# A change to a kernel

A Trainium2 kernel in Tile for eight cores. Each change is traced through the code before it is run; then its result is given, and at the end why.

## The inputs

From the reference program:

~~~python
D_MODEL = 1024
BATCH = 1
SEQ = 256
DEPTH = 2
GRID_W = 64
CTX_LEN = 256
N_MIXERS = 2
RET_HEADS = 4
RET_QK_DIM = D_MODEL // RET_HEADS
RET_V_DIM = 2 * D_MODEL // RET_HEADS
RET_CHUNK = 128
NAT_HEAD_DIM = 32
NAT_HEADS = D_MODEL // NAT_HEAD_DIM
NAT_WIN_ROWS = 8
NAT_WIN_COLS = 16
MLP_HIDDEN = 4 * D_MODEL
ROPE_BASE = 10000.0
LN_EPS = 1e-5
DN_ALPHA = (2.0 * DEPTH) ** 0.25
DN_BETA = (8.0 * DEPTH) ** -0.25
N_RET_LAYERS = (DEPTH + 1) // 2
N_NAT_LAYERS = DEPTH // 2
kernel_name = 'hybrid_retention_natten_dit'
_drawn_inputs = setup_float32
def setup_float32(seed: int = 0) -> dict:
    key = jax.random.key(0)
    ks = jax.random.split(key, 17)
    f32 = jnp.float32
    def nrm(k, shape, scale):
        return jax.random.normal(k, shape, f32) * scale
    qk_w = RET_HEADS * RET_QK_DIM
    v_w = RET_HEADS * RET_V_DIM
    base_decay = jnp.log(-jnp.log(1.0 - 2.0 ** (-5.0 - jnp.arange(RET_HEADS, dtype=f32))))
    return {
        'x': nrm(ks[0], (BATCH, SEQ, D_MODEL), 1.0),
        'c': nrm(ks[1], (BATCH, D_MODEL), 1.0),
        'ctx': nrm(ks[2], (BATCH, CTX_LEN, D_MODEL), 1.0),
        'c_ctx': nrm(ks[3], (D_MODEL,), 1.0),
        'ada_w': nrm(ks[4], (DEPTH, D_MODEL, 6 * D_MODEL), 0.5 * D_MODEL ** -0.5),
        'ada_b': nrm(ks[5], (DEPTH, 6 * D_MODEL), 0.02),
        'ret_w_in': nrm(ks[6], (N_RET_LAYERS, D_MODEL, 2 * qk_w + 2 * v_w), D_MODEL ** -0.5),
        'ret_w_o': nrm(ks[7], (N_RET_LAYERS, v_w, D_MODEL), DN_BETA * v_w ** -0.5),
        'ret_decay': base_decay + nrm(ks[8], (N_RET_LAYERS, 2, RET_HEADS), 0.1),
        'nat_w_in': nrm(ks[9], (N_NAT_LAYERS, D_MODEL, 3 * D_MODEL), D_MODEL ** -0.5),
        'nat_w_o': nrm(ks[10], (N_NAT_LAYERS, D_MODEL, D_MODEL), DN_BETA * D_MODEL ** -0.5),
        'nat_rpb': nrm(ks[11], (N_NAT_LAYERS, NAT_HEADS, 2 * NAT_WIN_ROWS - 1, 2 * NAT_WIN_COLS - 1), 0.1),
        'mlp_w1': nrm(ks[12], (DEPTH, D_MODEL, MLP_HIDDEN), D_MODEL ** -0.5),
        'mlp_w2': nrm(ks[13], (DEPTH, MLP_HIDDEN, D_MODEL), DN_BETA * MLP_HIDDEN ** -0.5),
        'ln_g': 1.0 + nrm(ks[14], (DEPTH, 2, D_MODEL), 0.02),
        'ln_b': nrm(ks[15], (DEPTH, 2, D_MODEL), 0.02),
    }
def setup_float32(seed=0):
    import zlib
    import numpy as np
    out = dict(_drawn_inputs(seed))
    spreads = {}
    factors = {'ada_b': 3.274, 'nat_rpb': 64.0}
    for name, (base, spread) in spreads.items():
        noise = np.random.default_rng([zlib.crc32(name.encode()), seed]).standard_normal(out[name].shape)
        drawn = base * np.exp(spread * noise) if base else spread * noise
        out[name] = jnp.asarray(drawn.astype(out[name].dtype))
    for name, factor in factors.items():
        out[name] = (out[name] * factor).astype(out[name].dtype)
    return out
def setup_inputs():
    return {k: jnp.asarray(v).astype(jnp.bfloat16) for k, v in setup_float32(0).items()}
~~~

## The kernel

This version passes the check below. Parts that the changes do not touch are left out, as marked.

~~~python
import numpy as np
import ml_dtypes
from concourse import mybir, bass
from concourse.libnrt import PhysicalAddress
BF = mybir.dt.bfloat16
F32 = mybir.dt.float32
ALU = mybir.AluOpType
ACT = mybir.ActivationFunctionType
AX = mybir.AxisListType
GROUPS = [list(range(8))]
ALPHA = (2.0 * 2) ** 0.25
EPS = 1e-5
# ... lines 13 to 42 left out
def _f32_consts():
# ... lines 44 to 46 left out
    hm = (p[:, None] // 32 == np.arange(4)[None, :]) * (32 ** -0.5)
    return np.concatenate([diff, hm, same * (0.25 / 256.0), ALPHA * np.eye(128)], 1).astype(np.float32)
# ... lines 49 to 55 left out
def kernel(tc, ins, outs):
    import contextlib
    nc = tc.nc
    pid = nc.sync.partition_id()
    pid_a = nc.scalar.partition_id()
    jj = pid % 2
    hh = pid // 2
# ... lines 63 to 67 left out
    with contextlib.ExitStack() as es:
        cst = es.enter_context(tc.sbuf_pool(name="cst", bufs=1))
# ... lines 70 to 76 left out
            return psp.tile(shape, dt, name=nm, tag="bank")
        def after(dma, dep):
            tc.add_manual_dep(dma.ins, dep.ins.name, mybir.DependencyInfo(mybir.DependencyClass.Sync, mybir.DependencyReason.DATA), reason="pace")
            return dma
        V, S_, P_, T_ = nc.vector, nc.scalar, nc.gpsimd, nc.tensor
        wz = cst.tile([128, 512], BF, name="wz")
        V.memset(wz[:], 0.0)
        wbank = wps.tile([128, 512], F32, name="wbank")
# ... lines 85 to 98 stand in the diff
        ab0a = cst.tile([128, 2], BF, name="ab0a")
        S_.dma_start(out=ab0a[:], in_=ins["ada_b"][0][bass.ds(pid_a * 256, 256)].rearrange("(b p) -> p b", p=128))
        cid = cst.tile([128, 128], BF, name="cid")
        S_.dma_start(out=cid[:], in_=bfc[:, 0:128])
        ident = cid[:]
        cb = cst.tile([128, 992], BF, name="cb")
        flip = cb[:, 544:672]
        neg = cb[:, 672:736].unsqueeze(1).broadcast_to([128, 4, 64])
        xown = act.tile([128, 2, 1024], BF, name="xown", tag="t4c")
        nc.sync.dma_start(out=xown[:, 0], in_=ins["x"][0][bass.ds(jj * 128, 128), :])
        nc.sync.dma_start(out=xown[:, 1], in_=ins["ctx"][0][bass.ds(jj * 128, 128), :])
        win = ins["ret_w_in"][0].rearrange("(k p) n -> p k n", p=128)
        wqk = wts.tile([128, 8, 2, 256], BF, name="wqk", tag="wqk")
        def load_wk(i):
            return nc.sync.dma_start(out=wqk[:, 4 * i:4 * i + 4, 1], in_=win[:, 4 * i:4 * i + 4, bass.ds(hh * 256 + 1024, 256)])
        load_wk(0)
        th = cst.tile([128, 2, 8], F32, name="th")
        S_.activation(th[:], cvec[:], ACT.Exp, scale=-1.0)
        V.tensor_scalar(out=th[:], in0=th[:], scalar1=1.0, scalar2=None, op0=ALU.add)
        V.reciprocal(th[:], th[:])
        scv = cst.tile([128, 8, 2], BF, name="scv")
        V.tensor_tensor(out=scv[:].rearrange("p k v -> p v k"), in0=th[:], in1=cvec[:], op=ALU.mult)
        fc = cst.tile([128, 388], F32, name="fc")
        diff, hm, blk, aid = fc[:, 0:128], fc[:, 128:132], fc[:, 132:260], fc[:, 260:388]
        dec = cst.tile([128, 2], BF, name="dec")
        S_.dma_start(out=dec[:], in_=ins["ret_decay"][0].rearrange("a b -> b a").broadcast_to([128, 2]))
        def ada_mm(w, nb):
            ps = bank([128, nb, 2], nm="ps_ada")
            for b in range(nb):
                for k in range(8):
                    T_.matmul(ps[:, b], lhsT=w[:, k, 128 * b:128 * b + 128], rhs=scv[:, k], start=(k == 0), stop=(k == 7))
            return ps
        def ada_send(ps, ab, nb, nm, st):
            mine = cst.tile([128, 2, nb], F32, name=f"mm{nm}")
            ev = V.tensor_tensor(out=mine[:], in0=ps[:].rearrange("p b v -> p v b"), in1=ab.unsqueeze(1).broadcast_to([128, 2, nb]), op=ALU.add)
            full = cst.tile([128, 2, 8, nb], F32, name=f"mf{nm}")
# ... lines 135 to 139 left out
        warm(11)
        ps = ada_mm(aw0a, 2)
# ... lines 142 to 147 left out
        told = cc.remote_sem_update_broadcast(passed).ins
        ij = cst.tile([64, 12, 2, 4, 16], BF, name="ij")
        for j in range(2):
            P_.tensor_copy(ij[:, :, j], ident[0:64, 0:48].rearrange("p (g c) -> p g c", c=4).unsqueeze(3).broadcast_to([64, 12, 4, 16]))
        after(load_wk(1), ev0)
        nc.sync.dma_start(out=wqk[:, :, 0], in_=win[:, :, bass.ds(hh * 256, 256)])
        wv = wts.tile([128, 8, 512], BF, name="wv", tag="wv")
        nc.sync.dma_start(out=wv[:], in_=win[:, :, bass.ds(hh * 512 + 2048, 512)])
        rope = cst.tile([128, 257], F32, name="rope")
        nc.sync.dma_start(out=rope[:], in_=ropec[bass.ds(jj * 128, 128), :])
        nc.sync.dma_start(out=fc[:, 0:132], in_=f32c[:, 0:132])
        wg = wts.tile([128, 8, 512], BF, name="wg", tag="wg")
        nc.sync.dma_start(out=wg[:], in_=win[:, :, bass.ds(hh * 512 + 4096, 512)])
        cosT = rope[:, 0:128].rearrange("p (r f) -> p r f", r=2).unsqueeze(2).broadcast_to([128, 2, 2, 64])
        sinT = rope[:, 128:256].rearrange("p (r f) -> p r f", r=2).unsqueeze(2).broadcast_to([128, 2, 2, 64])
        J = rope[:, 256:257]
        aw0b = wts.tile([128, 8, 512], BF, name="aw0b", tag="aw1")
        ab0b = cst.tile([128, 4], BF, name="ab0b")
        xT = act.tile([128, 2, 8, 128], BF, name="xT", tag="t4a")
        hT0 = act.tile([128, 2, 8, 128], BF, name="hT0", tag="t4b")
        for s in range(2):
            pt = bank([128, 8, 128], BF, nm="ps_xT")
            for k in range(8):
                T_.transpose(pt[:, k], xown[:, s, 128 * k:128 * k + 128], ident)
# ... lines 172 to 177 left out
        S_.dma_start(out=ab0b[:], in_=ins["ada_b"][0][bass.ds(pid_a * 512 + 2048, 512)].rearrange("(b p) -> p b", p=128))
        warm(4)
        op1 = cst.tile([128, 2, 8], F32, name="op1")
        V.tensor_scalar(out=op1[:], in0=mod0[:, :, 8:16], scalar1=1.0, scalar2=None, op0=ALU.add)
# ... lines 182 to 238 left out
        def rope_lat(ps, i):
            pv = ps[:].rearrange("p (r x f) -> p r x f", r=2, x=2)
# ... lines 241 to 243 left out
            first = V.tensor_tensor(out=ra, in0=pv, in1=cosT, op=ALU.mult)
            V.tensor_tensor(out=rb, in0=pv, in1=sinT, op=ALU.mult)
            V.tensor_tensor(out=ov[:, :, 0], in0=ra[:, :, 0], in1=rb[:, :, 1], op=ALU.subtract)
            V.tensor_tensor(out=ov[:, :, 1], in0=ra[:, :, 1], in1=rb[:, :, 0], op=ALU.add)
            return first
        def qk_tr(i, s):
            pt = bank([128, 2, 128], BF, nm="ps_qkT")
            for d in range(2):
                T_.transpose(pt[:, d], qkb[:, s, i, 128 * d:128 * d + 128], ident)
            V.tensor_copy((kT if i else qT)[:, :, s], pt[:])
        psk = proj(0, wqk[:, :, 1], 256)
        ps = proj(1, wqk[:, :, 1], 256)
        S_.activation(qkb[:, 1, 1], ps[:], ACT.Copy)
        psq = proj(0, wqk[:, :, 0], 256)
        ps = proj(1, wqk[:, :, 0], 256)
        S_.copy(qkb[:, 1, 0], ps[:])
        rope_lat(psk, 1)
        rope_lat(psq, 0)
        ps = proj(0, wv[:])
        S_.copy(vv[:, 0], ps[:])
# ... lines 264 to 266 left out
        ps = proj(1, wv[:])
        evkv = V.tensor_copy(vv[:, 1], ps[:])
        for arm in tc.SwitchCoreId([mybir.EngineType.Pool], n=128):
            pa = PhysicalAddress.from_phys(arm.pa.phys ^ 1)
            cc.remote_dma(kvp[:], kv[:], remote_sem=arrived, pid=pa.pnc, routing_id=arm.pa.rid, dma_engine_mask=0xFFFF)
# ... lines 272 to 278 left out
        def silu_gate(ps):
            tg = tmp.tile([128, 512], F32, name="tg")
            S_.activation(tg[:], ps[:], ACT.Exp, scale=-1.0)
            S_.activation(tg[:], tg[:], ACT.Ln, bias=1.0)
            S_.activation(tg[:], tg[:], ACT.Exp, scale=-1.0)
            return tg, ps
        def silu_mul(s, t):
            V.tensor_tensor(out=sg[:, s], in0=t[0][:], in1=t[1][:], op=ALU.mult)
# ... lines 287 to 289 left out
        after(nc.sync.dma_start(out=cb[:, 128:992], in_=bfc[:, 128:992]), evkv)
        nc.sync.dma_start(out=fc[:, 132:388], in_=f32c[:, 132:388])
        xr = act.tile([128, 2, 256], BF, name="xr")
        for s in range(2):
            for j in range(2):
                v = ins[("x", "ctx")[s]][0][bass.ds(pid * 16 + 128 * j, 16), :]
                nc.sync.dma_start(out=xr[64 * j:64 * j + 64, s], in_=v.rearrange("t (c f) -> c t f", c=4))
        wo = wts.tile([128, 4, 1024], BF, name="wo", tag="wo")
        after(nc.sync.dma_start(out=wo[:], in_=ins["ret_w_o"][0].rearrange("(e p) n -> p e n", p=128)), ev0b)
        lng = cst.tile([128, 4, 256], BF, name="lng")
        lnb = cst.tile([128, 4, 256], BF, name="lnb")
        for n in range(4):
            for t_, nm in ((lng, "ln_g"), (lnb, "ln_b")):
                v = ins[nm].rearrange("a b (c f) -> c (a b) f", c=4)
                P_.dma_start(out=t_[0:64, n], in_=v[:, n].unsqueeze(1).broadcast_to([4, 16, 256]))
        for t_ in (lng, lnb):
            P_.dma_start(out=t_[64:128], in_=t_[0:64])
        w1, w2 = [], []
        def load_w1(l, dep=None):
            w = wts.tile([128, 8, 512], BF, name=f"w1_{l}", tag=("w10", "wqk")[l])
            d = nc.sync.dma_start(out=w[:], in_=ins["mlp_w1"][l].rearrange("(k p) n -> p k n", p=128))
            if dep is not None:
                after(d, dep)
            w1.append(w)
        def load_w2(l, dep=None):
            w = wts.tile([128, 4, 1024], BF, name=f"w2_{l}", tag=("w20", "wv")[l])
            d = nc.sync.dma_start(out=w[:], in_=ins["mlp_w2"][l].rearrange("(e p) n -> p e n", p=128))
            if dep is not None:
# ... lines 318 to 327 stand in the diff
            nc.sync.dma_start(out=pad[16 * r:16 * r + 16, 48:79], in_=ins["nat_rpb"][0][:, 7 - r:11 - r, :])
        nc.sync.dma_start(out=pad_dram[:, :], in_=pad[:])
        def mod_rows(l, parts, gates):
            mb = cst.tile([128, 64], BF, name=f"modbf{l}")
            for o, a in parts:
                V.tensor_copy(mb[:, o:o + 16].rearrange("p (n u c) -> p n c u", n=2, u=2), a.rearrange("p (n c u) -> p n c u", n=2, u=2))
            o, a = gates
            V.tensor_copy(mb[:, o:64].rearrange("p (v n i) -> p v n i", n=2, i=8), a)
            return mb
        def mod_rows2(l, mb):
            pt = bank([64, 128], BF, nm="ps_modT")
            T_.transpose(pt[:], mb[:], ident)
            rows = cst.tile([64, 128], BF, name=f"modrows{l}")
            V.tensor_copy(rows[:], pt[:])
            return rows
        def row_pair(rows, x):
            ps = bank([128, 2, 2, 128], nm="ps_rows")
            for n in range(2):
# ... lines 346 to 359 stand in the diff
        def sel_c(c):
            o = 368 + 48 - 16 * c
            return cb[:, o:o + 128]
        class Block:
            def __init__(self, st, *dsts):
                self.ctx = tc.collective(replica_groups=GROUPS, shared_outs=[d[:] for d in dsts], sems=len(dsts), stream=st)
                self.cc = self.ctx.__enter__()
                self.dsts, self.n = dsts, 0
            def send(self, src, out=None, **kw):
                dst, sem = self.dsts[self.n], self.cc.sems[self.n]
                self.n += 1
                i = self.cc.remote_dma_broadcast_einops(dst[:] if out is None else out(dst), src, remote_sem=sem, **kw)
                self.cc.wait_inc(sem, i, acquire=[dst[:]])
                if self.n == len(self.dsts):
                    self.ctx.__exit__(None, None, None)
                return dst
            def a2a(self, src):
                return self.send(src, rearrange="R (S t) f -> S (R t) f", sizes={"S": 8, "t": 16})
            def gather(self, src):
                return self.send(src, out=lambda d: d[:].rearrange("p r j c t -> p r (j c t)"), repeat="R p f -> S p R f")
        def rc_tile(nm, tag):
            return act.tile([128, 1024], BF, name=f"rc{nm}", tag=tag)
        def hT_tile(nm, tag):
            return [act.tile([128, 8, 2, 4, 16], BF, name=f"hT{nm}{u}", tag=f"{tag}{u}") for u in "ab"]
        def rstd_chain(out, var):
            S_.activation(out, var, ACT.Ln, bias=epsc[:])
            S_.activation(out, out, ACT.Exp, scale=-0.5)
        S = act.tile([128, 2, 3, 128], BF, name="S")
        def scores(o, kt):
            ps = bank([128, 3, 128], nm="ps_s")
            for d in range(2):
                T_.matmul(ps[:, 0], lhsT=kt[:, d, 0], rhs=qT[:, d, 0], start=(d == 0), stop=(d == 1))
            for d in range(2):
                T_.matmul(ps[:, 1:3].rearrange("p a b -> p (a b)"), lhsT=kt[:, d, 1], rhs=qT[:, d].rearrange("p a b -> p (a b)"), start=(d == 0), stop=(d == 1))
            V.scalar_tensor_tensor(out=S[:, o, 0:2], in0=ps[:, 0:2], scalar=1.0 / 16.0, in1=msk[:, o], op0=ALU.mult, op1=ALU.mult)
            V.scalar_tensor_tensor(out=S[:, o, 2], in0=ps[:, 2], scalar=1.0 / 16.0, in1=msk[:, o, 0], op0=ALU.mult, op1=ALU.mult)
# ... lines 396 to 398 left out
        xb = Block(1, rc_tile("c0", "rcB0"), *hT_tile("c0", "hTc0"), rc_tile("c1", "rcB1"), *hT_tile("c1", "hTc1"))
        mb0 = mod_rows(0, [(0, mod0b[:, 0, 8:24]), (16, mod0b[:, 1, 8:24])], (32, m0v[:, :, 0::3]))
        class LN:
# ... lines 402 to 405 left out
            def begin(self):
                self.ps = bank([128, 256], nm="ps_red")
                if self.bf:
                    T_.matmul(self.ps[:], lhsT=cb[:, 736:864], rhs=self.ax, start=True, stop=False)
                    T_.matmul(self.ps[:], lhsT=cb[:, 864:992], rhs=self.ax, start=False, stop=False)
                else:
                    T_.matmul(self.ps[:], lhsT=aid, rhs=self.ax, start=True, stop=False)
            def add(self, rc, sel, last):
                for c in range(4):
                    T_.matmul(self.ps[:], lhsT=sel(c), rhs=rc[:, 256 * c:256 * c + 256], start=False, stop=(last and c == 3))
            def s1(self):
                self.mv = [act.tile([128, 1], F32, name=f"mv{self.nm}{i}") for i in range(2)]
                V.tensor_reduce(out=self.mv[0][:], in_=self.ps[:], axis=AX.X, op=ALU.add)
                sq = tmp.tile([128, 256], BF, name="sqs")
                S_.activation(sq[:], self.ps[:], ACT.Square, accum_out=self.mv[1][:])
            def s2(self):
                self.pm = bank([128, 2], nm="ps_st")
                for i in range(2):
                    T_.matmul(self.pm[:, i:i + 1], lhsT=blk, rhs=self.mv[i][:], start=True, stop=True)
            def s3(self):
                tot = act.tile([128, 4], F32, name=f"tot{self.nm}")
                V.tensor_scalar(out=tot[:, 2:3], in0=self.pm[:, 0:1], scalar1=self.pm[:, 0:1], scalar2=self.pm[:, 1:2], op0=ALU.mult, op1=ALU.subtract)
                V.tensor_scalar(out=tot[:, 2:3], in0=tot[:, 2:3], scalar1=-1.0, scalar2=0.0, op0=ALU.mult, op1=ALU.max)
                rstd_chain(tot[:, 3:4], tot[:, 2:3])
                self.tot = tot
            def n1(self, A):
                self.t_ = tmp.tile([128, 256], F32, name="lnt")
# ... lines 433 to 445 left out
            def tr(self):
                self.pt = [bank([128, 128], BF, nm="ps_hT") for u in range(2)]
                for u in range(2):
                    T_.transpose(self.pt[u][:], self.hb[:, 128 * u:128 * u + 128], ident)
            def send(self, block):
                hT = []
                for u in range(2):
                    hs = act.tile([128, 128], BF, name=f"hs{self.nm}{u}")
                    self.ev = V.tensor_copy(hs[:], self.pt[u][:])
                    hT.append(block.gather(hs[:]))
                return hT
        onT, rst, on, omv = [], [], [], []
        def o_stats(s):
# ... lines 459 to 462 left out
            omv.append(mv)
            r_ = act.tile([128, 1], F32, name=f"orstd{s}")
            rstd_chain(r_[:], mv[:, 1:2])
            rst.append(r_)
        def on_mul(s):
            o_ = act.tile([128, 512], BF, name=f"on{s}", tag=f"PT{2 + s}")
            V.scalar_tensor_tensor(out=o_[:], in0=po[s][:], scalar=omv[s][:, 0:1], in1=sg[:, s], op0=ALU.subtract, op1=ALU.mult)
            on.append(o_)
        def on_tr(s):
            pt = bank([128, 4, 128], BF, nm="ps_onT")
            for e4 in range(4):
                T_.transpose(pt[:, e4], on[s][:, 128 * e4:128 * e4 + 128], ident)
            o_ = act.tile([128, 4, 128], BF, name=f"onT{s}", tag=f"PT{s}")
            S_.copy(o_[:], pt[:])
            onT.append(o_)
        def ab(nm, pair, li):
            a_ = cst.tile([128, 256], F32, name=f"A{nm}")
            b_ = cst.tile([128, 256], F32, name=f"B{nm}")
            V.scalar_tensor_tensor(out=a_[:], in0=pair[:, 1], scalar=1.0, in1=lng[:, li], op0=ALU.add, op1=ALU.mult)
            V.scalar_tensor_tensor(out=b_[:], in0=pair[:, 1], scalar=1.0, in1=lnb[:, li], op0=ALU.add, op1=ALU.mult)
            V.tensor_tensor(out=b_[:], in0=b_[:], in1=pair[:, 0], op=ALU.add)
            return a_, b_
        po = []
        def o_mm(s):
# ... lines 487 to 491 left out
            for n, (o, b, v_) in enumerate(seq):
                T_.matmul(ps[:], lhsT=S[:, o, b], rhs=v_, start=(n == 0), stop=(n == len(seq) - 1))
            po.append(ps)
        silu_mul(0, g0)
        gt1, rws = [], []
# ... lines 497 to 499 left out
        psg = proj(1, wg[:], 512, {4: head0, 6: lambda: rws.append(mod_rows2(0, mb0))})
        rows0 = rws[0]
# ... lines 502 to 504 left out
        gt1.append(gate_row(rows0, 32, "g1_0"))
# ... lines 506 to 508 left out
        ys = [act.tile([128, 1024], BF, name=f"ys{s}", tag=f"uT{s}") for s in range(2)]
        def y_mm(s, n, mid=None):
            ps = bank([128, 512], nm="ps_y")
            for e4 in range(4):
                if mid is not None and e4 == 2:
                    mid()
                T_.matmul(ps[:], lhsT=onT[s][:, e4], rhs=wo[:, e4, 512 * n:512 * n + 512], start=(e4 == 0), stop=(e4 == 3))
            return ps
        def y_ev(s, n, ps):
            return V.scalar_tensor_tensor(out=ys[s][:, 512 * n:512 * n + 512], in0=ps[:], scalar=rst[s][:], in1=gt1[s][:, 512 * n:512 * n + 512], op0=ALU.mult, op1=ALU.mult)
        y_ev(0, 0, y_mm(0, 0))
        evy0 = y_ev(0, 1, y_mm(0, 1))
        rcs.append(xb.a2a(ys[0][:]))
# ... lines 522 to 553 stand in the diff
        def fblk(kk):
            return 2 * (kk % 4) + kk // 4
        def mlp1(l, hT, uT, m, mid=None):
            ps = bank([128, 2, 8, 16], nm="ps_u")
            for kk in range(8):
                if mid is not None and kk == 4:
                    mid()
                T_.matmul(ps[:], lhsT=w1[l][:, fblk(kk), 128 * m:128 * m + 128], rhs=rhs_k(hT, kk), start=(kk == 0), stop=(kk == 7))
            return square_relu(ps, uT, m)
        def square_relu(ps, uT, m):
# ... lines 564 to 566 left out
            return V.tensor_tensor(out=uT[:, m].rearrange("p j r t -> p (j r t)"), in0=ru[:], in1=ru[:], op=ALU.mult)
        def mlp1_halves(l, hT, uT, mids):
            ps = [bank([128, 2, 8, 16], nm="ps_u") for m in range(4)]
            for u in range(2):
                for m in range(4):
                    if (u, m) in mids:
                        mids[u, m]()
                    for kk in range(4 * u, 4 * u + 4):
                        T_.matmul(ps[m][:], lhsT=w1[l][:, fblk(kk), 128 * m:128 * m + 128], rhs=rhs_k(hT, kk), start=(kk == 0), stop=(kk == 7))
                    if u == 1:
                        square_relu(ps[m], uT, m)
        def mlp2_mm(l, uT, j, mid=None):
            ps = [bank([128, 512], nm="ps_y2") for n in range(2)]
            for n, ms in ((0, (0, 1, 2)), (1, (0, 1, 2)), (0, (3,)), (1, (3,))) if j == 0 else ((0, (0, 1, 2, 3)), (1, (0, 1, 2, 3))):
                if mid is not None and ms == (3,) and n == 0:
                    mid()
                for m in ms:
                    T_.matmul(ps[n][:], lhsT=uT[:, m, j].rearrange("p r t -> p (r t)"), rhs=w2[l][:, m, 512 * n:512 * n + 512], start=(m == 0), stop=(m == 3))
            return ps
        def mlp2_ev(ps, ys, j, gt):
            for n in range(2):
                ev = V.tensor_tensor(out=ys[:, j, 512 * n:512 * n + 512], in0=ps[n][:], in1=gt[:, 512 * n:512 * n + 512], op=ALU.mult)
            return ev
        def mlp2(l, uT, ys, j, gt):
            return mlp2_ev(mlp2_mm(l, uT, j), ys, j, gt)
        def new_u(nm):
            return act.tile([128, 4, 2, 8, 16], BF, name=f"uT{nm}", tag=f"uT{int(nm) % 2}")
        def new_ys(nm, tag):
            return act.tile([128, 2, 1024], BF, name=f"ysm{nm}", tag=tag)
        uT = [new_u("0"), new_u("1")]
        ysm = [new_ys("m00", "t4b"), new_ys("m01", "t4a")]
        def lc1a():
            lc[1].add(rcs[1], sel_c, True)
            lc[1].s1()
        def lc1():
            lc[1].s2()
# ... lines 603 to 609 stand in the diff
        def load_nw(i, dep=None):
            d = nc.sync.dma_start(out=nw[:, i], in_=nwin[:, :, bass.ds(pid * 128 + 1024 * i, 128)])
            if dep is not None:
                after(d, dep)
        rcm = [[None] * 2, [None] * 2]
        ps0 = mlp2_mm(0, uT[0], 0)
        mlp2_ev(ps0, ysm[0], 0, gt2[0])
        pada = ada_mm(aw1, 6)
        lc[1].tr()
        hT1[1] = lc[1].send(xb)
        mf1 = cst.tile([128, 2, 8, 6], F32, name="mf1")
        xb = Block(0, rc_tile("m00", "rcA0"), mf1, rc_tile("m01", "rcA1"))
        rcm[0][0] = xb.a2a(ysm[0][:, 0])
        mm1 = cst.tile([128, 2, 6], F32, name="mm1")
        V.tensor_tensor(out=mm1[:], in0=pada[:].rearrange("p b v -> p v b"), in1=ab1[:].unsqueeze(1).broadcast_to([128, 2, 6]), op=ALU.add)
        xb.send(mm1[:], repeat="R p v b -> S p v R b")
        ax1[1] = lc[1].resid(0)
        mod1 = mf1[:].rearrange("p v r b -> p v (r b)")
        ev01 = mlp2(0, uT[0], ysm[0], 1, gt2[0])
        rcm[0][1] = xb.a2a(ysm[0][:, 1])
        biasr = act.tile([128, 2, 4, 4, 64], BF, name="biasr", tag="t4e")
        for r in range(4):
            src = bass.AP(pad_dram, r * 16 * 128, [[1, 64], [128, 16], [1, 64]])
            d = nc.sync.dma_start(out=biasr[64 * (r % 2): 64 * (r % 2) + 64, r // 2].rearrange("p h i k -> p (h i) k"), in_=src)
            if r == 0:
                after(d, ev01)
        le = [LN("e0", ax1[0], 0), LN("e1", ax1[1], 1)]
        hT2 = [None] * 2
        mb1 = mod_rows(1, [(0, mod1[:, 0, 0:16]), (16, mod1[:, 1, 0:16]), (32, mod1[:, 0, 24:40])],
                         (48, mod1[:, 0:1].rearrange("p v (n i) -> p v n i", n=6)[:, :, 2::3]))
        evu = mlp1(0, hT1[1], uT[1], 0)
# ... lines 641 to 643 left out
        nc.sync.dma_start(out=nwo[:], in_=ins["nat_w_o"][0])
        mlp1(0, hT1[1], uT[1], 1)
        m2 = []
        mlp1(0, hT1[1], uT[1], 2, lambda: m2.append(mod_rows2(1, mb1)))
        rows1 = m2[0]
        AB1 = [ab("10", row_pair(rows1, 0), 1)]
        le[0].begin()
        for j in range(2):
            le[0].add(rcm[0][j], lambda c, j=j: sel_e(c, j), j == 1)
        le[0].s1()
        def le0():
            le[0].s2()
# ... lines 656 to 662 stand in the diff
        hT2[0] = le[0].send(xb)
        mlp2_ev(pse, ysm[1], 0, gt2[1])
        rcm[1][0] = xb.a2a(ysm[1][:, 0])
        mlp2(0, uT[1], ysm[1], 1, gt2[1])
        rcm[1][1] = xb.a2a(ysm[1][:, 1])
        xe = Block(2, *hT_tile("e1", "hTe1"))
        g1n = gate_row(rows1, 48, "g1n", "g1_0")
        AB1.append(ab("11", row_pair(rows1, 2), 1))
        ax2 = le[0].resid(1)
        P_.tensor_tensor(out=nwo[:], in0=nwo[:], in1=g1n[:], op=ALU.mult)
        kN = act.tile([128, 2, 256], BF, name="kN")
        vN = act.tile([128, 4, 128], BF, name="vN")
        qz = act.tile([128, 4, 256], BF, name="qz", tag="qz")
        def nat_proj(i, s):
            ps = bank([128, 2, 8, 16], nm="ps_nat")
            for kk in range(8):
                T_.matmul(ps[:], lhsT=nw[:, i, fblk(kk)], rhs=rhs_k(hT2[s], kk), start=(kk == 0), stop=(kk == 7))
            return ps[:].rearrange("p j r t -> p (j r t)")
        def nat_v(s, ps=None):
            ps = nat_proj(2, s) if ps is None else ps
            vT = tmp.tile([128, 256], BF, name="vT")
            S_.copy(vT[:], ps)
            return vT
        def nat_vt(s, vT, eng):
            pt = bank([128, 2, 128], BF, nm="ps_vT")
            for j in range(2):
                T_.transpose(pt[:, j], vT[:, 128 * j:128 * j + 128], ident)
            eng.tensor_copy(vN[:, 2 * s:2 * s + 2], pt[:])
        nmx = act.tile([128, 2, 2, 4], F32, name="nmx")
        sme = act.tile([128, 2, 2, 4], F32, name="sme")
# ... lines 693 to 702 stand in the diff
                    T_.matmul(ps[:, i].rearrange("p (i k) -> p i k", i=4), lhsT=flip, rhs=neg, start=False, stop=True)
            SC[j, hp, s] = ps
        def smax(j, hp, s):
            V.tensor_reduce(out=nmx[:, j, s, 2 * hp:2 * hp + 2], in_=SC[j, hp, s][:], axis=AX.X, op=ALU.max, negate=True)
        def sexp(j, hp, s):
            Pm = act.tile([128, 2, 256], BF, name=f"Pm{j}{hp}{s}")
            for i in range(2):
                h = 2 * hp + i
                S_.activation(Pm[:, i], SC[j, hp, s][:, i], ACT.Exp, bias=nmx[:, j, s, h:h + 1], accum_out=sme[:, j, s, h:h + 1])
            Ps[j, hp, s] = Pm
        def ptr(j, hp, s, eng):
            pt = bank([128, 4, 128], BF, nm="ps_pT")
            for i in range(2):
                for k in range(2):
                    T_.transpose(pt[:, 2 * i + k], Ps[j, hp, s][:, i, 128 * k:128 * k + 128], ident)
            PT = act.tile([128, 4, 128], BF, name=f"PT{j}{hp}{s}", tag=f"PT{2 * j + hp}")
            if eng is not S_:
                eng.tensor_copy(PT[:], pt[:])
            else:
                S_.copy(PT[:], pt[:])
            PTs[j, hp, s] = PT
        def pv(j, hp, s):
            if s not in pso:
                pso[s] = bank([128, 2, 128], nm="ps_on")
            for i in range(2):
                h = 2 * hp + i
                for k in range(2):
                    T_.matmul(pso[s][:, j, 32 * h:32 * h + 32], lhsT=PTs[j, hp, s][:, 2 * i + k], rhs=vN[:, 2 * s + k, 32 * h:32 * h + 32], start=(k == 0), stop=(k == 1))
        ysn = new_ys("n", "t4c")
        rcn = [None] * 2
        ol = act.tile([128, 2, 128], F32, name="ol")
        def comb1():
            mn = act.tile([128, 2, 4], F32, name="mn")
            V.tensor_tensor(out=mn[:], in0=nmx[:, :, 0], in1=nmx[:, :, 1], op=ALU.min)
            V.tensor_tensor(out=cmb[:], in0=mn[:].unsqueeze(2).broadcast_to([128, 2, 2, 4]), in1=nmx[:], op=ALU.subtract)
# ... lines 738 to 756 stand in the diff
        def nat_o2(j, ob):
            pt = bank([128, 128], BF, nm="ps_obT")
            T_.transpose(pt[:], ob[:], ident)
            oT = act.tile([128, 128], BF, name=f"oT{j}")
            V.tensor_copy(oT[:], pt[:])
            return oT
        xn = []
        def nat_out(j, oT):
# ... lines 765 to 794 stand in the diff
        sexp(0, 0, 0)
        score(0, 1, 0)
        smax(0, 1, 0)
# ... lines 798 to 859 stand in the diff
        ln = LN("n", ax2, 0)
        ln.begin()
        warm(2)
        for j in range(2):
            ln.add(rcn[j], lambda c, j=j: sel_e(c, j), j == 1)
        ln.s1()
        warm(4)
        ln.s2()
        ln.s3()
        ln.n1(AB2[0][:])
        ln.n2(AB2[1][:])
        warm(6)
# ... lines 872 to 878 stand in the diff
        ys3 = new_ys("m1", "t4d")
        mlp1_halves(1, hT3, u3, {})
        fps, fpm = [], []
        fmv = [act.tile([128, 1], F32, name=f"fmv{i}") for i in range(2)]
        ftot, fhb = act.tile([128, 2], F32, name="ftot"), act.tile([128, 256], BF, name="fhb")
        def fin_add(j):
            for c in range(4):
                T_.matmul(fps[j][:], lhsT=sel_e(c, j), rhs=rc3[j][:, 256 * c:256 * c + 256], start=False, stop=(c == 3))
        def fin_stats(j):
            h = slice(64 * j, 64 * j + 64)
# ... lines 889 to 894 stand in the diff
        def fin_norm(j):
            h = slice(64 * j, 64 * j + 64)
            m, t_ = fpm[j], ftot
            V.tensor_scalar(out=t_[h, 0:1], in0=m[h, 0:1], scalar1=m[h, 0:1], scalar2=m[h, 1:2], op0=ALU.mult, op1=ALU.subtract)
            V.tensor_scalar(out=t_[h, 0:1], in0=t_[h, 0:1], scalar1=-1.0, scalar2=0.0, op0=ALU.mult, op1=ALU.max)
            S_.activation(t_[h, 1:2], t_[h, 0:1], ACT.Ln, bias=epsc[h])
            S_.activation(t_[h, 1:2], t_[h, 1:2], ACT.Exp, scale=-0.5)
            x = tmp.tile([128, 256], F32, name="lnt")
            V.scalar_tensor_tensor(out=x[h], in0=fps[j][h], scalar=m[h, 0:1], in1=lng[h, 3], op0=ALU.subtract, op1=ALU.mult)
            return x
        def fin_send(j, x):
            h, t_ = slice(64 * j, 64 * j + 64), ftot
            V.scalar_tensor_tensor(out=fhb[h], in0=x[h], scalar=t_[h, 1:2], in1=lnb[h, 3], op0=ALU.mult, op1=ALU.add)
            xf.send(fhb[h], repeat="R p f -> S p R f")
        rc3 = []
        for j in range(2):
            mlp2(1, u3, ys3, j, g2n)
            rc3.append(xf.a2a(ys3[:, j]))
        for j in range(2):
            fps.append(bank([128, 256], nm="ps_f"))
            T_.matmul(fps[j][:], lhsT=aid, rhs=ax3, start=True, stop=False)
        ov = outs[0][0].rearrange("(j r t) (c f) -> c j t r f", j=2, r=8, c=4)
# ... lines 917 to 924 stand in the diff
            for c in range(4):
                engs[c].dma_start(out=ov[c, j], in_=og[64 * j + 16 * c:64 * j + 16 * c + 16])
~~~

## The check

Each version is built for the chip and then run in the instruction-level simulator with its race detector on. The run must end, and the outputs must be finite and agree with the reference within bounds. A version can fail by a data race, a semaphore race, a deadlock, NaN or inf, wrong values, a read of memory that it has not written, or a refusal by the build. The simulator fills memory that was never written with NaN and refuses most reads of bytes that still belong to an earlier tile. Tile gives a tile its slot at its first write; tiles of one tag take their slots in the order in which the code first writes them, while other ready work may be reordered; a deadlock over slots is found when the kernel is built.

## Change 1, to the kernel above

~~~diff
--- before.py
+++ after.py
@@ -85,14 +85,14 @@
         def warm(n, cols=512):
             for _ in range(n):
                 T_.matmul(wbank[:, 0:cols], lhsT=wz[:, 0:128], rhs=wz[:, 0:cols], start=True, stop=True)
-        S_.preload_act_table_set("natural_log_exp_and_others")
         epsc = cst.tile([128, 1], F32, name="epsc")
         V.memset(epsc[:], EPS)
         pad = cst.tile([64, 128], BF, name="pad")
         V.memset(pad[:], 0.0)
         cvec = cst.tile([128, 2, 8], BF, name="cvec")
-        nc.sync.dma_start(out=cvec[:, 0], in_=ins["c"][0].rearrange("(p k) -> p k", p=128))
+        S_.dma_start(out=cvec[:, 0], in_=ins["c"][0].rearrange("(p k) -> p k", p=128))
         S_.dma_start(out=cvec[:, 1], in_=ins["c_ctx"][:].rearrange("(p k) -> p k", p=128))
+        S_.preload_act_table_set("natural_log_exp_and_others")
         adw = [ins["ada_w"][l].rearrange("(p k) n -> p k n", p=128) for l in range(2)]
         aw0a = wts.tile([128, 8, 256], BF, name="aw0a", tag="aw1")
         nc.sync.dma_start(out=aw0a[:], in_=adw[0][:, :, bass.ds(pid * 256, 256)])
@@ -318,10 +318,8 @@
                 after(d, dep)
             w2.append(w)
         aw1 = wts.tile([128, 8, 768], BF, name="aw1", tag="aw1b")
-        def load_aw1(i, dep=None):
-            d = nc.sync.dma_start(out=aw1[:, 4 * i:4 * i + 4], in_=adw[1][:, 4 * i:4 * i + 4, bass.ds(pid * 768, 768)])
-            if dep is not None:
-                after(d, dep)
+        def load_aw1(a, b):
+            nc.sync.dma_start(out=aw1[:, a:b], in_=adw[1][:, a:b, bass.ds(pid * 768, 768)])
         ab1 = cst.tile([128, 6], BF, name="ab1")
         nc.sync.dma_start(out=ab1[:], in_=ins["ada_b"][1][bass.ds(pid * 768, 768)].rearrange("(b p) -> p b", p=128))
         for r in range(4):
@@ -346,14 +344,21 @@
                 for u in range(2):
                     T_.matmul(ps[:, n, u], lhsT=ij[:, 2 * (x + n) + u].rearrange("p j c t -> p (j c t)"), rhs=rows[:], start=True, stop=True)
             return ps[:].rearrange("p n u f -> p n (u f)")
-        def gate_row(rows, r, nm, tag=None):
-            t_ = cst.tile([128, 1024], BF, name=nm, tag=tag or nm)
+        def gate_mm(rows, r):
+            pss = []
             for n in range(2):
                 ps = bank([128, 4, 128], nm="ps_gate")
                 for i in range(4):
                     T_.matmul(ps[:, i], lhsT=ident[0:64, r + 4 * n + i:r + 4 * n + i + 1].broadcast_to([64, 128]), rhs=rows[:], start=True, stop=True)
-                S_.copy(t_[:, 512 * n:512 * n + 512], ps[:].rearrange("p i f -> p (i f)"))
+                pss.append(ps)
+            return pss
+        def gate_cp(pss, nm, tag=None):
+            t_ = cst.tile([128, 1024], BF, name=nm, tag=tag or nm)
+            for n in range(2):
+                S_.copy(t_[:, 512 * n:512 * n + 512], pss[n][:].rearrange("p i f -> p (i f)"))
             return t_
+        def gate_row(rows, r, nm, tag=None):
+            return gate_cp(gate_mm(rows, r), nm, tag)
         def sel_e(c, j):
             o = 128 + 112 - (64 * j + 16 * c)
             return cb[:, o:o + 128]
@@ -522,32 +527,34 @@
         silu_mul(1, g1)
         on_mul(1)
         load_w1(0, evy0)
-        load_aw1(0)
-        AB0 = [ab("00", row_pair(rows0, 0), 0)]
+        load_aw1(0, 3)
         lc = [LN(f"c{s}", xr[:, s], s, bf=True) for s in range(2)]
         hT1, ax1 = [None] * 2, [None] * 2
+        rp0 = row_pair(rows0, 0)
         lc[0].begin()
         warm(2)
         lc[0].add(rcs[0], sel_c, True)
         lc[0].s1()
+        AB0 = [ab("00", rp0, 0)]
         on_tr(1)
+        gmm = gate_mm(rows0, 48)
         lc[0].s2()
         lc[0].s3()
+        gt1.append(gate_cp(gmm, "g1_1"))
         lc[0].n1(AB0[0][0][:])
         lc[0].n2(AB0[0][1][:])
         psy0 = y_mm(1, 0)
         lc[0].tr()
         hT1[0] = lc[0].send(xb)
-        gt1.append(gate_row(rows0, 48, "g1_1"))
         psy1 = y_mm(1, 1)
         y_ev(1, 0, psy0)
         evy1 = y_ev(1, 1, psy1)
         rcs.append(xb.a2a(ys[1][:]))
         load_w2(0, evy1)
-        load_aw1(1)
+        load_aw1(3, 8)
         ax1[0] = lc[0].resid(0)
         AB0.append(ab("01", row_pair(rows0, 2), 0))
-        gt2 = [gate_row(rows0, 40, "g2_0"), gate_row(rows0, 56, "g2_1")]
+        gt2 = [gate_row(rows0, 40, "g2_0")]
         lc[1].begin()
         def rhs_k(hT, kk):
             return hT[kk // 4][:, :, :, kk % 4, :].rearrange("p r j t -> p j r t")
@@ -603,7 +610,8 @@
             lc[1].s3()
             lc[1].n1(AB0[1][0][:])
             lc[1].n2(AB0[1][1][:])
-        mlp1_halves(0, hT1[0], uT[0], {(1, 1): lc1a, (1, 3): lc1})
+        mlp1_halves(0, hT1[0], uT[0], {(1, 0): lambda: gt2.append(gate_row(rows0, 56, "g2_1")), (1, 2): lc1a})
+        lc1()
         nwin = ins["nat_w_in"][0].rearrange("(k p) n -> p k n", p=128)
         nw = wts.tile([128, 3, 8, 128], BF, name="nw", tag="wg")
         nwo = wts.tile([128, 1024], BF, name="nwo", tag="wo")
@@ -656,7 +664,8 @@
             le[0].s3()
             le[0].n1(AB1[0][0][:])
             le[0].n2(AB1[0][1][:])
-        mlp1(0, hT1[1], uT[1], 3, le0)
+        mlp1(0, hT1[1], uT[1], 3)
+        le0()
         xb = Block(1, *hT_tile("e0", "hTe0"), rc_tile("m10", "rcB0"), rc_tile("m11", "rcB1"))
         pse = mlp2_mm(0, uT[1], 0)
         le[0].tr()
@@ -693,10 +702,12 @@
         cmb = act.tile([128, 2, 2, 4], F32, name="cmb")
         SC, Ps, PTs = {}, {}, {}
         pso = {}
-        def score(j, hp, s):
+        def score(j, hp, s, mid=None):
             ps = bank([128, 2, 256], nm="ps_sn")
             for i in range(2):
                 h = 2 * hp + i
+                if mid is not None and i == 1:
+                    mid()
                 T_.matmul(ps[:, i], lhsT=qz[:, h, 128 * j:128 * j + 128], rhs=kN[:, s], start=True, stop=(s == 1))
                 if s == 0:
                     T_.matmul(ps[:, i], lhsT=flip, rhs=biasr[:, j, h].rearrange("p i k -> p (i k)"), start=False, stop=False)
@@ -738,19 +749,19 @@
             S_.activation(cmb[:], cmb[:], ACT.Exp)
         def heads(t):
             return t.rearrange("p (h d) -> p h d", h=4)
-        def comb2(j):
-            den = act.tile([128, 2, 4], F32, name=f"den{j}")
-            V.tensor_tensor(out=den[:], in0=cmb[:, j], in1=sme[:, j], op=ALU.mult)
-            rs = act.tile([128, 4], F32, name=f"rs{j}")
-            V.tensor_tensor(out=rs[:], in0=den[:, 0], in1=den[:, 1], op=ALU.add)
+        def comb2():
+            den = act.tile([128, 2, 2, 4], F32, name="den")
+            V.tensor_tensor(out=den[:], in0=cmb[:], in1=sme[:], op=ALU.mult)
+            rs = act.tile([128, 2, 4], F32, name="rs")
+            V.tensor_tensor(out=rs[:], in0=den[:, :, 0], in1=den[:, :, 1], op=ALU.add)
             V.reciprocal(rs[:], rs[:])
-            cw = act.tile([128, 2, 4], F32, name=f"cw{j}")
-            V.tensor_tensor(out=cw[:], in0=cmb[:, j], in1=rs[:].unsqueeze(1).broadcast_to([128, 2, 4]), op=ALU.mult)
-            V.tensor_tensor(out=heads(ol[:, j]), in0=heads(pso[0][:, j]), in1=cw[:, 0].unsqueeze(2).broadcast_to([128, 4, 32]), op=ALU.mult)
+            cw = act.tile([128, 2, 2, 4], F32, name="cw")
+            V.tensor_tensor(out=cw[:], in0=cmb[:], in1=rs[:].unsqueeze(2).broadcast_to([128, 2, 2, 4]), op=ALU.mult)
+            V.tensor_tensor(out=ol[:].rearrange("p j (h d) -> p j h d", h=4), in0=pso[0][:].rearrange("p j (h d) -> p j h d", h=4), in1=cw[:, :, 0].unsqueeze(3).broadcast_to([128, 2, 4, 32]), op=ALU.mult)
             return cw
         def nat_o1(j, cw):
             oc = act.tile([128, 128], F32, name=f"oc{j}")
-            V.tensor_tensor(out=heads(oc[:]), in0=heads(pso[1][:, j]), in1=cw[:, 1].unsqueeze(2).broadcast_to([128, 4, 32]), op=ALU.mult)
+            V.tensor_tensor(out=heads(oc[:]), in0=heads(pso[1][:, j]), in1=cw[:, j, 1].unsqueeze(2).broadcast_to([128, 4, 32]), op=ALU.mult)
             ob = act.tile([128, 128], BF, name=f"ob{j}")
             V.tensor_tensor(out=ob[:], in0=ol[:, j], in1=oc[:], op=ALU.add)
             return ob
@@ -765,30 +776,32 @@
             for n in range(2):
                 ps = bank([128, 512], nm="ps_yn")
                 T_.matmul(ps[:], lhsT=oT[:], rhs=nwo[:, 512 * n:512 * n + 512], start=True, stop=True)
-                if n == 0 and j == 1:
-                    V.tensor_copy(ysn[:, j, 0:512], ps[:])
+                if n == 1:
+                    V.tensor_copy(ysn[:, j, 512:1024], ps[:])
                 else:
                     S_.copy(ysn[:, j, 512 * n:512 * n + 512], ps[:])
             rcn[j] = xn[0].a2a(ysn[:, j])
         pairs = [(0, 0), (0, 1), (1, 0), (1, 1)]
+        le[1].begin()
         ps = nat_proj(1, 0)
         S_.copy(kN[:, 0], ps)
-        le[1].begin()
         for j in range(2):
             le[1].add(rcm[1][j], lambda c, j=j: sel_e(c, j), j == 1)
         le[1].s1()
         ps = nat_proj(0, 0)
+        for h in range(2):
+            S_.activation(qz[:, h], ps, ACT.Copy, scale=hm[:, h:h + 1])
         le[1].s2()
         le[1].s3()
-        for h in range(2):
-            S_.activation(qz[:, h], ps, ACT.Copy, scale=hm[:, h:h + 1])
         le[1].n1(AB1[1][0][:])
         le[1].n2(AB1[1][1][:])
         vT = nat_v(0)
-        le[1].tr()
-        hT2[1] = le[1].send(xe)
-        score(0, 0, 0)
-        xn.append(Block(0, rc_tile("n0", "rcA0"), rc_tile("n1", "rcA1"), *hT_tile("n", "hTc1")))
+        def e1_send():
+            le[1].tr()
+            hT2.append(le[1].send(xe))
+            xn.append(Block(0, rc_tile("n0", "rcA0"), rc_tile("n1", "rcA1"), *hT_tile("n", "hTc1")))
+        score(0, 0, 0, e1_send)
+        hT2[1] = hT2.pop()
         for h in range(2, 4):
             S_.activation(qz[:, h], ps, ACT.Copy, scale=hm[:, h:h + 1])
         smax(0, 0, 0)
@@ -798,62 +811,64 @@
         sexp(0, 1, 0)
         score(1, 0, 0)
         smax(1, 0, 0)
-        score(1, 1, 0)
         sexp(1, 0, 0)
-        smax(1, 1, 0)
-        nat_vt(0, vT, V)
         load_w1(1, le[1].ev)
         load_w2(1)
         psk, psv = [bank([128, 2, 8, 16], nm="ps_nat") for i in range(2)]
-        for u in range(2):
-            for i, ps in ((1, psk), (2, psv)):
-                for kk in range(4 * u, 4 * u + 4):
-                    T_.matmul(ps[:], lhsT=nw[:, i, fblk(kk)], rhs=rhs_k(hT2[1], kk), start=(kk == 0), stop=(kk == 7))
-                if i == 1 and u == 1:
-                    S_.copy(kN[:, 1], ps[:].rearrange("p j r t -> p (j r t)"))
-        sexp(1, 1, 0)
-        ptr(0, 0, 0, V)
+        def ctx_proj(i, ps, u):
+            for kk in range(4 * u, 4 * u + 4):
+                T_.matmul(ps[:], lhsT=nw[:, i, fblk(kk)], rhs=rhs_k(hT2[1], kk), start=(kk == 0), stop=(kk == 7))
+        ctx_proj(1, psk, 0)
+        ctx_proj(2, psv, 0)
+        ctx_proj(1, psk, 1)
+        S_.copy(kN[:, 1], psk[:].rearrange("p j r t -> p (j r t)"))
+        score(1, 1, 0)
+        smax(1, 1, 0)
+        ctx_proj(2, psv, 1)
         score(0, 0, 1)
         smax(0, 0, 1)
+        sexp(1, 1, 0)
+        nat_vt(0, vT, V)
+        ptr(0, 0, 0, V)
         vT = nat_v(1, psv[:].rearrange("p j r t -> p (j r t)"))
         sexp(0, 0, 1)
-        ptr(0, 1, 0, V)
         score(0, 1, 1)
         smax(0, 1, 1)
+        ptr(0, 1, 0, V)
         sexp(0, 1, 1)
         nat_vt(1, vT, V)
         pv(0, 0, 0)
-        ptr(1, 0, 0, V)
         score(1, 0, 1)
         smax(1, 0, 1)
+        ptr(1, 0, 0, V)
         sexp(1, 0, 1)
-        ptr(0, 0, 1, V)
+        pv(0, 1, 0)
         score(1, 1, 1)
         smax(1, 1, 1)
+        sexp(1, 1, 1)
+        ptr(0, 0, 1, V)
+        warm(1)
         comb1()
-        sexp(1, 1, 1)
-        pv(0, 1, 0)
         ptr(1, 1, 0, V)
+        pv(1, 0, 0)
         ptr(0, 1, 1, V)
+        pv(0, 0, 1)
         warm(2)
-        pv(0, 0, 1)
-        pv(1, 0, 0)
+        pv(1, 1, 0)
+        ptr(1, 0, 1, V)
         pv(0, 1, 1)
-        warm(1)
-        pv(1, 1, 0)
-        cw0 = comb2(0)
-        ob0 = nat_o1(0, cw0)
-        ptr(1, 0, 1, V)
-        oT0 = nat_o2(0, ob0)
+        warm(2)
         ptr(1, 1, 1, S_)
         pv(1, 0, 1)
-        cw1 = comb2(1)
+        warm(1)
+        cw = comb2()
+        pv(1, 1, 1)
+        warm(1)
+        ob0 = nat_o1(0, cw)
+        ob1 = nat_o1(1, cw)
+        oT0 = nat_o2(0, ob0)
+        oT1 = nat_o2(1, ob1)
         nat_out(0, oT0)
-        pv(1, 1, 1)
-        ob1 = nat_o1(1, cw1)
-        warm(1)
-        oT1 = nat_o2(1, ob1)
-        warm(1)
         nat_out(1, oT1)
         AB2 = ab("2", row_pair(rows1, 4), 2)
         g2n = gate_row(rows1, 56, "g2n", "g1_1")
@@ -872,7 +887,7 @@
         ln.tr()
         hT3 = ln.send(xn[0])
         ax3 = ln.resid(2)
-        warm(8)
+        warm(6)
         og = act.tile([128, 8, 256], BF, name="og", tag="t4e")
         xf = Block(1, rc_tile("f0", "rcB0"), rc_tile("f1", "rcB1"), og[0:64], og[64:128])
         u3 = new_u("2")
@@ -889,6 +904,8 @@
             V.tensor_reduce(out=fmv[0][h], in_=fps[j][h], axis=AX.X, op=ALU.add)
             sq = tmp.tile([128, 256], BF, name="sqs")
             S_.activation(sq[h], fps[j][h], ACT.Square, accum_out=fmv[1][h])
+        def fin_mean(j):
+            h = slice(64 * j, 64 * j + 64)
             fpm.append(bank([128, 2], nm="ps_fst"))
             for i in range(2):
                 T_.matmul(fpm[j][:, i:i + 1], lhsT=blk[h], rhs=fmv[i][h], start=True, stop=True)
@@ -917,8 +934,10 @@
         fin_add(0)
         fin_stats(0)
         fin_add(1)
+        fin_mean(0)
         x0 = fin_norm(0)
         fin_stats(1)
+        fin_mean(1)
         fin_send(0, x0)
         fin_send(1, fin_norm(1))
         for j, engs in enumerate(((nc.sync,) * 4, (nc.scalar, nc.gpsimd, nc.sync, nc.scalar))):
~~~

### Trace

1. Hunks in order.
   - Start: the `cvec[:, 0]` load moves to the ACT queue and the table preload goes after it.
   - `load_aw1(a, b)` takes a k range in place of a half.
   - `gate_row` is split into `gate_mm` (two `bank` tiles) and `gate_cp`.
   - Layer 0: `row_pair(rows0, 0)`, its `ab` and the `g1_1` gate are re-placed; the `g2_1` gate moves into `mlp1_halves`.
   - `lc1` and `le0` move from inside matmul groups to after them.
   - `score` gains `mid`; `comb2` handles both j together; `nat_out` changes evacuation engine.
   - `le[1].begin`, the send of `hT2[1]` and the attention sequence are reordered.
   - `fin_mean` is cut from `fin_stats`; warm counts change.

2. Start. Are both halves of `cvec` written before use, and is the table in place? `cvec[:, 0]` and `cvec[:, 1]` are two `S_.dma_start` calls, and `S_.activation(th[:], cvec[:], ACT.Exp...)` comes later, ordered by Tile on the tile. Between the old and new preload places only DMAs are issued on ACT, no activation. The Trainium skill's DMA page says issuing engines share the same 16 DMA engines; what orders the loads before the activation is Tile's wait on the tile, whichever queue is used.

3. `aw1`. The calls are `load_aw1(0, 3)` and `load_aw1(3, 8)`: k 0,1,2 then 3..7, all 8. `ada_mm(aw1, 6)` reads k 0..7. Source and destination slices are both `a:b`, shapes [128,3,768] and [128,5,768]. Covered.

4. Gate banks. `gate_mm` writes two `bank` tiles before the first copy in the text, where formerly the first tile's copy stood between. The tightest place is the `(1, 0)` callback in `mlp1_halves`. Live there: four `ps_u` opened in u=0, `lc[1].ps` from `lc[1].begin()`, and two `ps_gate`, 7 in all. `row_pair(rows0, 2)` was consumed by `ab`, `psy0/psy1` by `y_ev`, the `g2_0` gate by its copies, and `lc[0]`'s banks by steps earlier in the text. `wbank` is the eighth bank. PSUM has 8 banks of 2 KiB, so 7 plus 1 just fits if the pool has 7 slots; the pool's line is left out. With 6, the second gate tile would wait for the first gate tile, whose copy needs only its own matmuls. The printed lines show no cycle.

5. Is `gt2[1]` there when read? The lambda appends during `mlp1_halves(0, ...)`; the first reader is `mlp2_ev(pse, ysm[1], 0, gt2[1])`, well after. `mlp2_ev(ps0, ysm[0], 0, gt2[0])` uses index 0, appended earlier. The `(1, 2)` key calls `lc1a` once, and `lc1()` follows the function, so `s2` reads `mv` after `s1`. The sends on `xb` keep their order: `rcs[0]`, two `hT1[0]`, `rcs[1]`, two `hT1[1]`, matching its six destinations.

6. Layer 0 head. `rp0` holds one bank through `begin`, `add` and `s1`; `AB0[0]` is built before `n1(AB0[0][0][:])`. Live at most: `rp0`, `ps_red`, then `ps_onT`, two `ps_gate`, `ps_st`, inside 7. `gt1[1]` is appended before `y_ev(1, 0, psy0)`. `le0` runs after `mlp1(..., 3)` and before `le[0].tr()`, so `hb` is ready.

7. `score(0, 0, 0, e1_send)`. Head 0's group runs start, bias, flip with stop before `mid` fires at i=1; the transposes go to two other banks, so they do not clear bits in `ps_sn`. Head 1's own start clears the bank's bits, but by the PSUM page not the data, and head 0 has finished. `qz[:, 0:2]` and `kN[:, 0]` are written earlier in text. `hT2.append(...)` makes a list of 3 and `hT2[1] = hT2.pop()` restores 2 entries. `xn[0]` exists before `nat_out`; `le[1].ev` is set before `load_w1(1, le[1].ev)`. `xe` has two destinations, both sent before the stream-0 block opens.

8. Context projections. `psk` gets kk 0..3, then 4..7, start at 0 and stop at 7; `psv` likewise in another bank, so interleaving disturbs no bits. `kN[:, 1]` is copied before `score(0, 0, 1)`. `score(1, 1, 0)` reads `kN[:, 0]`. `nat_vt(0, vT, V)` precedes the rebind `vT = nat_v(1, ...)`, so the `vT` slot can recycle and each transpose reads its own tile. Banks around `score(0, 0, 1)`: `psv`, SC110, SC001, plus `ps_vT` and `ps_pT`, 5.

9. PT slots. Could `ptr(j, hp, 1)` need a slot whose last reader comes later? Tag PT0: `pv(0,0,0)` precedes `ptr(0,0,1)`. PT1: `pv(0,1,0)` precedes `ptr(0,1,1)`. PT2: `pv(1,0,0)` precedes `ptr(1,0,1)`. PT3: `pv(1,1,0)` precedes `ptr(1,1,1, S_)`. Every `pv(.,.,1)` also follows its own `ptr`, and `nat_vt(1)` precedes them all. No slot wait points forward.

10. Statistics. `comb1` reads all of `nmx`; the eighth `smax`, (1,1,1), is just above it. `comb2` reads all of `sme`; the eighth `sexp` is above `comb1`. It reads `pso[0]` for both j: `pv` 000, 010, 100, 110 all precede. `nat_o1` reads `pso[1]` after `pv(1,1,1)`.

11. `comb2` shapes. `cmb`, `sme`, `den`, `cw` are [128, j, s, h]. `rs = den[:, :, 0] + den[:, :, 1]` is [128, j, h]; `unsqueeze(2)` spreads over s. `cw[:, :, 0].unsqueeze(3)` is [128,2,4,32], steps 8, 1, 0: three free dims, as many as `comb1`'s `mn` operand needs. One PSUM input, `pso[0]`; the output `ol` splits 128 into 4×32. `cw[:, j, 1]` is [128,4], the right s. Values are those of the per-j form.

12. `nat_out`: n=0 on ACT, n=1 on DVE, 512:1024 written by the second; both halves of `ysn[:, j]` are filled before `a2a`. `oT0` and `oT1` are separate names.

13. Tail. `fin_mean(0)` follows `fin_stats(0)` and appends `fpm[0]`; `fin_mean(1)` appends `fpm[1]` before `fin_norm(1)`. `h` is defined anew in `fin_mean`. `fin_stats(1)` writes rows 64..127 of `fmv` while `fin_mean(0)` contracts rows 0..63. Four `bank` tiles are opened. `x0` is sent before `fin_norm(1)` makes the next `lnt`.

14. Weighing. No fault was found. The riskiest new access is the pair of gate banks inside `mlp1_halves`, at most 7 live tiles beside `wbank`; 7 slots hold them, and the pool's line is left out. The batched `comb2` is closed by `pv(1, 1, 0)` standing before it. The forecast is a pass, with the unseen slot count as the remaining doubt.

Verdict before the run: it passes the check (chance of passing: 86 in 100).

### Result

The version passed the check.

## Why change 1 passed

A near version read memory that it had not written, or went out of bounds:

~~~text
concourse.bass_interp.WorkerFailure: Worker process crashed during simulation: 2 (exit code 1), 3 (exit code 1), 5 (exit code 1)
Worker 2 raised RuntimeError: Attempt to read data for sbuf tensor ysmn_1193 (id: 147) accessed memory that's potentially conflicting with
- xown_136 (line 107, id: 14)
(The other workers' errors are in this exception's `raised`, and on stderr.)
~~~

From that version to this one:

~~~diff
--- before.py
+++ after.py
@@ -778,5 +778,5 @@
                 T_.matmul(ps[:], lhsT=oT[:], rhs=nwo[:, 512 * n:512 * n + 512], start=True, stop=True)
                 if n == 1:
-                    V.tensor_copy(ysn[:, j, 0:512], ps[:])
+                    V.tensor_copy(ysn[:, j, 512:1024], ps[:])
                 else:
                     S_.copy(ysn[:, j, 512 * n:512 * n + 512], ps[:])
~~~

The near version broke in `nat_out`, where the change alters which engine evacuates which half of `ysn`. In the passing version, `if n == 1:` sends the second matmul's result to `V.tensor_copy(ysn[:, j, 512:1024], ps[:])`, while n=0 falls to `S_.copy(ysn[:, j, 512 * n:512 * n + 512], ps[:])`, which is 0:512. Both halves of `ysn[:, j]` are therefore written, for j=0 and j=1, before `xn[0].a2a(ysn[:, j])` reads all 1024 columns.

The near version kept the old literal `0:512` under the new condition `n == 1`. Columns 512:1024 were then never written for either j, and 0:512 was written twice. `ysn` comes from `new_ys("n", "t4c")`, and `xown` also carries `tag="t4c"`, so the unwritten bytes still belonged to `xown`. The message names that pair: a read of `ysmn` conflicting with `xown`. The reader is likely the `a2a` send, as it reads the whole row. The deciding rule is the checker's, stated under the check: most reads of bytes that still belong to an earlier tile are refused, this one among them.

On a chip. No chip run of this version is shown, and a pass in the simulator leaves that open.

The trace in hindsight. The forecast was right. Step 12 decided it: it took each n to its columns and found both halves filled before `a2a`. It did not note that `ysn` reuses `xown`'s tag, which is what the near version's message shows.

Step 6's live list is only an upper bound: `rp0` is read by `ab("00", rp0, 0)` before `on_tr(1)`, so "`rp0`, `ps_red`, then `ps_onT`, two `ps_gate`, `ps_st`" need not all be live; the bound of 7 is unhurt.

Step 4 rested on the left-out pool line; the pass settles that the slots do not deadlock at build. It also settles the operand shapes of step 11 in the simulator.

To carry over. When a change swaps the condition that picks an engine for one half of a tile, check every literal slice under it against the loop index, so that the branches together write all columns the later send reads.
